# A change to a kernel

A Trainium2 kernel in Tile. Each change is traced through the code before it is run; then its result is given, and at the end why.

## The inputs

From the reference program:

~~~python
D_MODEL = 1024
BATCH = 1
SEQ = 256
DEPTH = 2
DEC_BATCH = 8
DEC_SEQ = 8
PAST_LEN = 2048
PAGE_SIZE = 128
N_META = 16
GLA_HEADS = 4
GLA_DK = D_MODEL // 2 // GLA_HEADS
GLA_DV = D_MODEL // GLA_HEADS
GLA_KEY = GLA_HEADS * GLA_DK
GLA_VAL = GLA_HEADS * GLA_DV
GATE_RANK = 16
GATE_TAU = 16.0
CHUNK = 64
CONV_CH = D_MODEL
CONV_WIDTH = 31
D_FF = 2816
EPS = 1e-6
SPLITS = (GLA_KEY, GLA_KEY, GLA_VAL, GLA_VAL, GATE_RANK, 2 * CONV_CH, D_MODEL, D_MODEL)
D_IN = GLA_KEY * 2 + GLA_VAL * 2 + GATE_RANK + 2 * CONV_CH + 2 * D_MODEL
kernel_name = "gla_conformer_conv_macaron_decode_step"
_first_inputs = setup_inputs
_narrow_inputs = setup_inputs
~~~

The reference program's inputs, by name, type and shape:

~~~text
x_prompt: float32 [1, 256, 1024]
x_sample: float32 [8, 8, 1024]
state_gla: float32 [2, 8, 4, 128, 256]
cache_conv: float32 [2, 8, 30, 1024]
meta_tokens: float32 [16, 1024]
norm_ffn1: float32 [2, 1024]
w_ffn1_gate: float32 [2, 1024, 2816]
w_ffn1_up: float32 [2, 1024, 2816]
w_ffn1_down: float32 [2, 2816, 1024]
norm_mix: float32 [2, 1024]
w_in: float32 [2, 1024, 7184]
w_decay_up: float32 [2, 16, 512]
b_decay: float32 [2, 512]
gla_norm: float32 [2, 1024]
w_dw: float32 [2, 31, 1024]
b_dw: float32 [2, 1024]
conv_norm: float32 [2, 1024]
w_pw: float32 [2, 1024, 1024]
w_out: float32 [2, 1024, 1024]
norm_ffn2: float32 [2, 1024]
w_ffn2_gate: float32 [2, 1024, 2816]
w_ffn2_up: float32 [2, 1024, 2816]
w_ffn2_down: float32 [2, 2816, 1024]
norm_final: float32 [1024]
~~~

## The kernel

This version passes the check below.

~~~python
from contextlib import ExitStack
import numpy as np
import concourse.bass as bass
import concourse.tile as tile
from concourse import mybir
from concourse._compat import with_exitstack
F32 = mybir.dt.float32
F32R = mybir.dt.float32r
U32 = mybir.dt.uint32
AF = mybir.ActivationFunctionType
ALU = mybir.AluOpType
D = 1024
KB = D // 128
DEPTH = 2
META = 16
SEQ = 256
NS = 8
LS = 8
NSAMP = NS * LS
T = SEQ + NSAMP + META
TY = SEQ + NSAMP
TP = 384
PROMPT = META + SEQ
FF = 2816
FB = FF // 128
HEADS = 4
DK = 128
DV = 256
RANK = 16
TAPS = 31
HIST = TAPS - 1
EPS = 1e-6
TAU = 16.0
UP = HIST + PROMPT
US = HIST + LS
UW = UP + NS * US
CHUNK = 128
HALF = CHUNK // 2
NCH = SEQ // CHUNK
O_Q, O_K, O_V, O_G, O_LR = 0, 512, 1024, 2048, 3072
O_A = O_LR + RANK
O_GA = O_A + D
O_MA = O_GA + D
O_MB = O_MA + D
V_F1, V_MIX, V_GLA, V_CN, V_F2, V_BDW = 0, 16, 32, 48, 64, 80
V_FIN = 96
V_DW = 104
NV = V_DW + DEPTH * KB * TAPS
C_ID = 0
C_SEQ = 128
C_CUM = C_SEQ + NS
TAIL = NSAMP + META
N_CUM = 2 * CHUNK + 2 * TAIL
NC_CONST = C_CUM + N_CUM
V_WIDTH = (352, 344, 344)
V_OFF = (0, 336, 680)
def weight_plan():
    plan = []
    for l in range(DEPTH):
        plan += [("gu", l, 1, i) for i in range(2 * FB)]
        plan += [("dn", l, 1, i) for i in range(4 * KB)]
        plan += [("glu", l, 0, i) for i in range(6)]
        plan += [("v", l, O_V, i) for i in range(12)]
        plan += [("glu", l, 0, i) for i in range(6, 2 * KB)]
        plan += [("in", l, O_Q, i) for i in range(4)]
        plan += [("in", l, O_K, i) for i in range(4)]
        plan += [("in", l, O_G, i) for i in range(8)]
        plan += [("in", l, O_MA, i) for i in range(8)]
        plan += [("in", l, O_MB, i) for i in range(8)]
        plan += [("pw", l, 0, i) for i in range(8)]
        plan += [("out", l, 0, i) for i in range(8)]
        plan += [("gu", l, 2, i) for i in range(2 * FB)]
        plan += [("dn", l, 2, i) for i in range(4 * KB)]
    return plan
DN_CUT = (0, 6, 11, 17, 22)
def piece_shape(kind, i):
    if kind == "dn":
        return DN_CUT[i % 4 + 1] - DN_CUT[i % 4], 128
    if kind == "v":
        return KB // 4, V_WIDTH[i // 4]
    return KB, 128
class Clocked:
    def __init__(self, eng, add):
        self.eng = eng
        self.add = add
    def __getattr__(self, name):
        fn = getattr(self.eng, name)
        def call(*args, **kw):
            out = kw["out"] if "out" in kw else args[0]
            n = 1
            for x in out.shape[1:]:
                n *= x
            self.add(n * {"reciprocal": 6.25}.get(name, 1.04) + 110.0)
            return fn(*args, **kw)
        return call
@with_exitstack
def trunk_kernel(ctx, tc, wts, x_in, vecs, consts, masks, wdecay, cache, state,
                 y_out, sp_out, ss_out, u_out):
    nc = tc.nc
    PE, ACT, POOL, SP = nc.tensor, nc.scalar, nc.gpsimd, nc.sync
    clock = {"pe": 0.0, "dve": 0.0}
    def dve_time(t):
        clock["dve"] += t
    DVE = Clocked(nc.vector, dve_time)
    def mm(out, a, b, start, stop):
        n = 1
        for x in b.shape[1:]:
            n *= x
        clock["pe"] += (n / 2.4 + 2.5) * (4 if b.dtype == F32 else 1)
        PE.matmul(out, a, b, start=start, stop=stop)
    cst = ctx.enter_context(tc.tile_pool(name="cst", bufs=1))
    wpool = ctx.enter_context(tc.tile_pool(name="wts", bufs=2))
    tmp = ctx.enter_context(tc.tile_pool(name="tmp", bufs=2))
    psum = ctx.enter_context(tc.tile_pool(name="psum", bufs=4, space=bass.MemoryType.PSUM))
    h = cst.tile([128, KB, T], F32, name="h")
    xh = cst.tile([128, KB, TP], F32R, name="xh")
    xl = cst.tile([128, KB, TP], F32R, name="xl")
    u = cst.tile([128, KB, UW], F32, name="u")
    vec = cst.tile([128, NV], F32, name="vec")
    con = cst.tile([128, NC_CONST], F32, name="con")
    msk = cst.tile([128, 3 * 128], U32, name="msk")
    ones_d = cst.tile([128, 128], F32, name="ones_d")
    ones_v = cst.tile([128, 128], F32, name="ones_v")
    eps = cst.tile([128, 1], F32, name="eps")
    one = cst.tile([128, 1], F32, name="one")
    scratch = cst.tile([128, 1], F32, name="scratch")
    probs = [cst.tile([128, 3, 128], F32, name=f"probs{i}") for i in range(2)]
    ident = con[:, C_ID:C_ID + 128]
    seqm = con[:, C_SEQ:C_SEQ + NS]
    def vcol(base, l, b, n=KB):
        return vec[:, base + l * n + b:base + l * n + b + 1]
    def bank(name, tag="mm", bufs=4):
        return psum.tile([128, 512], F32, tag=tag, name=name, bufs=bufs)
    def row(name, bufs=2, dt=F32):
        return tmp.tile([128, T], dt, tag=name, name=name, bufs=bufs)
    def grp(g):
        return slice(g * 128, (g + 1) * 128)
    class Weights:
        RAW = 4
        SPLIT = 5
        LEAD = 3
        def __init__(self):
            self.plan = weight_plan()
            self.raw = {}
            self.hl = {}
            self.loaded = 0
            self.split_to = 0
            self.at = -1
            self.off = [0]
            for kind, _, _, i in self.plan:
                nk, nw = piece_shape(kind, i)
                self.off.append(self.off[-1] + 128 * nk * nw)
        def load(self, upto):
            while self.loaded <= min(upto, len(self.plan) - 1):
                i = self.loaded
                nk, nw = piece_shape(self.plan[i][0], self.plan[i][3])
                t = wpool.tile([128, 1024], F32, tag="raw", name=f"raw{i}", bufs=self.RAW)
                SP.dma_start(t[:, :nk * nw], wts[self.off[i]:self.off[i + 1]].rearrange("(p c) -> p c", p=128))
                self.raw[i] = t
                self.loaded += 1
        def split(self, upto):
            while self.split_to <= min(upto, len(self.plan) - 1):
                i = self.split_to
                kind = self.plan[i][0]
                nk, nw = piece_shape(kind, self.plan[i][3])
                self.load(i)
                raw = self.raw.pop(i)[:, :nk * nw]
                wh = wpool.tile([128, 1024], F32R, tag="wh", name=f"wh{i}", bufs=self.SPLIT)
                wl = wpool.tile([128, 1024], F32R, tag="wl", name=f"wl{i}", bufs=self.SPLIT)
                ACT.copy(wh[:, :nk * nw], raw)
                eng = DVE if kind in ("gu", "dn", "out") else POOL
                eng.tensor_tensor(out=wl[:, :nk * nw], in0=raw, in1=wh[:, :nk * nw].bitcast(F32), op=ALU.subtract)
                self.hl[i] = [t[:, :nk * nw].rearrange("p (k c) -> p k c", k=nk) for t in (wh, wl)]
                self.split_to += 1
        def use(self, kind):
            self.at += 1
            i = self.at
            assert self.plan[i][0] == kind, (self.plan[i], kind)
            self.split(i + self.LEAD)
            self.load(self.split_to + self.RAW - 1)
            return self.hl.pop(i)
    W = Weights()
    tasks = []
    filler = [None]
    def fill():
        if filler[0] is not None and clock["dve"] + 7000.0 < clock["pe"]:
            if next(filler[0], 0) == 0:
                filler[0] = None
    def tick():
        task = tasks.pop(0) if tasks else None
        if task is not None:
            task()
        fill()
    def mm3(out, w, a, k, start, stop, n, wk=None):
        wk = k if wk is None else wk
        wh, wl = w[0][:, wk], w[1][:, wk]
        ah, al = a[0][:, k, 0:n], a[1][:, k, 0:n]
        mm(out[:, 0:n], wh, ah, start, False)
        mm(out[:, 0:n], wh, al, False, False)
        mm(out[:, 0:n], wl, ah, False, stop)
    X = (xh, xl)
    def proj(out, w, a, n=T):
        for k in range(KB):
            mm3(out, w, a, k, k == 0, k == KB - 1, n)
            tick()
    def proj_pair(o0, o1, w0, w1, a, n=T, ready=KB - 1):
        for o, w in ((o0, w0), (o1, w1)):
            for k in range(ready):
                mm3(o, w, a, k, k == 0, False, n)
        for k in range(ready, KB):
            for o, w in ((o0, w0), (o1, w1)):
                mm3(o, w, a, k, False, k == KB - 1, n)
    class Norm:
        def __init__(self):
            self.sum = None
            self.last = None
        def add(self, src, n=T, eng=POOL):
            if self.sum is None:
                self.sum = tmp.tile([128, TP], F32, tag="ssum", name="ssum", bufs=2)
                POOL.memset(self.sum[:, n:TP], 0.0)
                ACT.activation(self.sum[:, 0:n], src, AF.Square)
            else:
                sq = row("sq", bufs=2)
                ACT.activation(sq[:, 0:n], src, AF.Square)
                eng.tensor_tensor(out=self.sum[:, 0:n], in0=self.sum[:, 0:n], in1=sq[:, 0:n], op=ALU.add)
        def rstd(self, ones, n=T):
            return self.inverse(self.mean_sqrt(ones, n), n)
        def add_last(self, src, n=T):
            self.last = row("sq", bufs=2)
            ACT.activation(self.last[:, 0:n], src, AF.Square)
        def mean_sqrt(self, ones, n=T):
            ps = bank("nrm", "aux", 2)
            mm(ps[:, 0:n], ones, self.sum[:, 0:n], True, self.last is None)
            if self.last is not None:
                mm(ps[:, 0:n], ones, self.last[:, 0:n], False, True)
            sd = row("sd", bufs=1)
            ACT.activation(sd[:, 0:n], ps[:, 0:n], AF.Sqrt, bias=eps)
            return sd
        def inverse(self, sd, n=T):
            r = row("rstd", bufs=2)
            DVE.reciprocal(r[:, 0:n], sd[:, 0:n])
            return r
    def emit_x(b, gcol, norm, n=T, add=True):
        src = h[:, b, 0:n]
        ACT.activation(xh[:, b, 0:n], src, AF.Identity, scale=gcol)
        DVE.scalar_tensor_tensor(out=xl[:, b, 0:n], in0=src, scalar=gcol, in1=xh[:, b, 0:n].bitcast(F32),
                                 op0=ALU.mult, op1=ALU.subtract)
        if add:
            norm.add(src, n)
    def ffn(norm, next_block, n=T, ready=KB - 1, aside=None):
        rstd = None
        with tc.tile_pool(name="ffn", bufs=1, reuse_waits="tile") as fp:
            ah = fp.tile([128, FB, T], F32R, name="act_hi")
            al = fp.tile([128, FB, T], F32R, name="act_lo")
            for j in range(FB):
                pg = bank("pg", *(("mm", 4), ("cv", 1))[j % 3 == 2])
                pu = bank("pu", *(("mm", 4), ("cs", 1))[j % 3 == 2])
                w0 = W.use("gu")
                if j == 8 and aside is not None:
                    aside()
                if j == 0:
                    w1 = W.use("gu")
                    proj_pair(pg, pu, w0, w1, X, n, ready)
                    rstd = norm.rstd(ones_d, n)
                else:
                    proj(pg, w0, X, n)
                DVE.tensor_tensor(out=pg[:, 0:n], in0=pg[:, 0:n], in1=rstd[:, 0:n], op=ALU.mult)
                s = row("gate", bufs=2)
                ACT.activation(s[:, 0:n], pg[:, 0:n], AF.Silu)
                if j:
                    w1 = W.use("gu")
                    proj(pu, w1, X, n)
                DVE.tensor_tensor(out=pu[:, 0:n], in0=pu[:, 0:n], in1=rstd[:, 0:n], op=ALU.mult)
                DVE.tensor_tensor(out=pu[:, 0:n], in0=pu[:, 0:n], in1=s[:, 0:n], op=ALU.mult)
                ACT.copy(ah[:, j, 0:n], pu[:, 0:n])
                DVE.tensor_tensor(out=al[:, j, 0:n], in0=pu[:, 0:n], in1=ah[:, j, 0:n].bitcast(F32),
                                  op=ALU.subtract)
            ACT.activation(scratch, eps, AF.Sqrt)
            for m in range(KB):
                pd = bank("pd")
                for q in range(4):
                    w = W.use("dn")
                    for k in range(DN_CUT[q], DN_CUT[q + 1]):
                        mm3(pd, w, (ah, al), k, k == 0, k == FB - 1, n, k - DN_CUT[q])
                DVE.scalar_tensor_tensor(out=h[:, m, 0:n], in0=pd[:, 0:n], scalar=0.5, in1=h[:, m, 0:n],
                                         op0=ALU.mult, op1=ALU.add)
                next_block(m)
    def u_sample(b):
        return u[:, b, UP:UW].rearrange("p (s w) -> p s w", s=NS)
    def mixer(l, norm, next_block):
        last = l == DEPTH - 1
        n = TY if last else T
        skip = META if last else 0
        clock["pe"] = clock["dve"] = 0.0
        mx, gl, kx = ExitStack(), ExitStack(), ExitStack()
        mp = mx.enter_context(tc.tile_pool(name="mix", bufs=1, reuse_waits="tile"))
        gp = gl.enter_context(tc.tile_pool(name="gla", bufs=1, reuse_waits="tile"))
        kp = kx.enter_context(tc.tile_pool(name="key", bufs=1, reuse_waits="tile"))
        lah = mp.tile([128, 3, 512], F32R, tag="wg", name="lah")
        lal = mp.tile([128, 3, 512], F32R, tag="sb", name="lal")
        qt = gp.tile([128, HEADS, T], F32, name="qt")
        kt = gp.tile([128, HEADS, TP], F32, name="kt")
        kuT = gp.tile([128, 4, HEADS * DK], F32, name="kuT")
        v = gp.tile([128, 3, HEADS * DV], F32, name="v")
        dec = gp.tile([128, HEADS, 2 * NCH + NS], F32, name="dec")
        rT = gp.tile([128, 3], F32, name="rT")
        alr = kp.tile([128, TP], F32R, name="alr")
        wds = kp.tile([128, 512], F32R, name="wds")
        wdec = kp.tile([128, 512], F32, tag="la", name="wdec", bufs=3)
        wdr = kp.tile([128, 512], F32R, tag="la", name="wdr", bufs=3)
        lr = kp.tile([128, 3, RANK], F32, name="lr")
        la = {}
        cum = kp.tile([128, N_CUM], F32R, name="cum")
        lrs = kp.tile([128, 3, 128], F32, name="lrs")
        ku = kp.tile([128, HEADS, TP], F32, name="ku")
        ACT.dma_start(wdec, wdecay[l])
        for t in (kt, ku):
            POOL.memset(t[:, :, T:TP], 0.0)
        POOL.memset(lrs, 0.0)
        for c in (RANK, 64 + RANK):
            POOL.memset(lrs[:, :, c:c + 1], 1.0)
        ACT.copy(cum, con[:, C_CUM:])
        ACT.copy(wds[0:64], wdec[0:64])
        ACT.copy(wdr[64:128], wdec[64:128])
        POOL.tensor_tensor(out=wds[64:128], in0=wdec[64:128], in1=wdr[64:128].bitcast(F32), op=ALU.subtract)
        POOL.memset(kuT[0:64, 3], 0.0)
        cnorm = Norm()
        ready = [0]
        def conv_gen():
            for b in range(KB):
                while b >= ready[0]:
                    yield 1
                acc = bank("acc", "cv", 1)
                acs = bank("acs", "cs", 1)
                us = u_sample(b)
                accs = acs[:, 0:NSAMP].rearrange("p (s w) -> p s w", s=NS)
                for i in range(TAPS):
                    wcol = vec[:, V_DW + (l * KB + b) * TAPS + i:V_DW + (l * KB + b) * TAPS + i + 1]
                    for o, src in ((acc[:, skip:PROMPT], u[:, b, skip + i:PROMPT + i]), (accs, us[:, :, i:i + LS])):
                        if i == 0:
                            DVE.tensor_scalar(out=o, in0=src, scalar1=wcol, scalar2=vcol(V_BDW, l, b),
                                              op0=ALU.mult, op1=ALU.add)
                        else:
                            DVE.scalar_tensor_tensor(out=o, in0=src, scalar=wcol, in1=o, op0=ALU.mult, op1=ALU.add)
                    if i == TAPS - 1:
                        ACT.copy(u[:, b, 0:SEQ], acc[:, META:PROMPT])
                        ACT.copy(u[:, b, SEQ:TY], acs[:, 0:NSAMP])
                        if not last:
                            ACT.copy(u[:, b, TY:T], acc[:, 0:META])
                        cnorm.add(u[:, b, 0:n], n)
                    yield 1
        conv = conv_gen()
        def decay_lr():
            for c in (0, 64):
                ACT.copy(lrs[:, :, c:c + RANK].bitcast(F32R), lr)
            POOL.tensor_tensor(out=lrs[:, :, 32:32 + RANK], in0=lr, in1=lrs[:, :, 0:RANK], op=ALU.subtract)
        def decay_alr():
            pt = bank("plr", "aux", 2)
            for g in range(3):
                PE.transpose(pt[:, grp(g)], lrs[:, g], ident)
                clock["pe"] += 108.0
            ACT.copy(alr, pt[:, :TP])
        pz = {}
        def decay_z(g):
            pz[g] = bank("pz", *(("aux", 2) if g < 2 else ("mm", 4)))
            mm(pz[g], alr[:, grp(g)], wds, True, True)
            la[g] = kp.tile([128, 512], F32, tag="la", name="la", bufs=3)
            ACT.activation(la[g], pz[g], AF.Abs)
        def decay_exp():
            for g in range(3):
                ACT.activation(la[g], la[g], AF.Exp, scale=-1.0)
        def decay_ln():
            for g in range(3):
                ACT.activation(la[g], la[g], AF.Ln, bias=one)
        def decay_min(g):
            DVE.scalar_tensor_tensor(out=la[g], in0=pz[g], scalar=0.0, in1=la[g], op0=ALU.min, op1=ALU.subtract)
        def decay_split(g):
            ACT.copy(lah[:, g], la[g])
            POOL.tensor_tensor(out=lal[:, g], in0=la[g], in1=lah[:, g].bitcast(F32), op=ALU.subtract)
        def cumulate(out, hd, g):
            hs = slice(hd * DK, (hd + 1) * DK)
            m = cum[:, 0:2 * CHUNK] if g < NCH else cum[:, 2 * CHUNK:N_CUM]
            mm(out, lah[:, g, hs], m, True, False)
            mm(out, lal[:, g, hs], m, False, True)
        def decay_prompt(hd):
            pb = bank("pb", "aux", 2)
            for g in range(NCH):
                cumulate(pb[:, 2 * g * CHUNK:2 * (g + 1) * CHUNK], hd, g)
            v4 = pb.rearrange("p (g x c) -> p g x c", g=NCH, x=2)
            for dst, x, sign in ((qt, 0, 1.0), (kt, 0, -1.0), (ku, 1, 1.0)):
                ACT.activation(dst[:, hd, 0:SEQ].rearrange("p (g c) -> p g c", g=NCH), v4[:, :, x], AF.Exp,
                               scale=sign / TAU)
            ACT.activation(dec[:, hd, 0:2 * NCH], pb[:, CHUNK - 1::CHUNK], AF.Exp, scale=1.0 / TAU)
        def decay_tail(h0):
            pb = bank("pbt", "aux", 2)
            for e in range(2):
                cumulate(pb[:, 2 * e * TAIL:2 * (e + 1) * TAIL], h0 + e, NCH)
            v4 = pb[:, 0:4 * TAIL].rearrange("p (h x c) -> p h x c", h=2, x=2)
            hh = slice(h0, h0 + 2)
            for dst, x, sign in ((qt, 0, 1.0), (kt, 0, -1.0), (ku, 1, 1.0)):
                ACT.activation(dst[:, hh, SEQ:T], v4[:, :, x], AF.Exp, scale=sign / TAU)
            ACT.activation(dec[:, hh, 2 * NCH:], v4[:, :, 0, LS - 1:NSAMP:LS], AF.Exp, scale=1.0 / TAU)
        def decay_end():
            POOL.memset(ku[:, :, CHUNK - 1:SEQ:CHUNK], 1.0)
        def v_proj(i):
            nw = V_WIDTH[i]
            pv = [bank("pv") for _ in range(3)]
            for c in range(4):
                wh, wl = W.use("v")
                for g in range(3):
                    for k in range(2):
                        kk = 2 * c + k
                        mm(pv[g][:, :nw], xh[:, kk, grp(g)], wh[:, k], kk == 0, False)
                        mm(pv[g][:, :nw], xl[:, kk, grp(g)], wh[:, k], False, False)
                        mm(pv[g][:, :nw], xh[:, kk, grp(g)], wl[:, k], False, kk == KB - 1)
                        tick()
            nv = nw - (RANK if i == 0 else 0)
            if i == 0:
                for g in range(3):
                    ACT.activation(lr[:, g], pv[g][:, nv:nw], AF.Identity, scale=rT[:, g:g + 1])
            for g in range(3):
                ACT.activation(v[:, g, V_OFF[i]:V_OFF[i] + nv], pv[g][:, :nv], AF.Identity, scale=rT[:, g:g + 1])
        shared = {}
        def glu_block(j):
            pa, pg = bank("pa"), bank("pga")
            w0 = W.use("glu")
            if j == 0:
                w1 = W.use("glu")
                proj_pair(pg, pa, w0, w1, X)
                shared["rstd"] = norm.rstd(ones_d)
                pt = bank("rT", "aux", 2)
                for g in range(3):
                    mm(pt[:, g:g + 1], norm.sum[:, grp(g)], ones_d[:, 0:1], True, True)
                sT = tmp.tile([128, 3], F32, tag="sT", name="sT", bufs=1)
                ACT.activation(sT, pt[:, 0:3], AF.Sqrt, bias=eps)
                DVE.reciprocal(rT, sT)
            else:
                proj(pg, w0, X)
            DVE.tensor_tensor(out=pg[:, :T], in0=pg[:, :T], in1=shared["rstd"], op=ALU.mult)
            s = row("gate", bufs=2)
            ACT.activation(s, pg[:, :T], AF.Sigmoid)
            if j:
                w1 = W.use("glu")
                proj(pa, w1, X)
            DVE.tensor_tensor(out=pa[:, :T], in0=pa[:, :T], in1=shared["rstd"], op=ALU.mult)
            DVE.tensor_tensor(out=u[:, j, HIST:HIST + META], in0=pa[:, TY:T], in1=s[:, TY:T], op=ALU.mult)
            DVE.tensor_tensor(out=u[:, j, HIST + META:UP], in0=pa[:, :SEQ], in1=s[:, :SEQ], op=ALU.mult)
            DVE.tensor_tensor(
                out=u_sample(j)[:, :, HIST:US],
                in0=pa[:, SEQ:TY].rearrange("p (s w) -> p s w", s=NS),
                in1=s[:, SEQ:TY].rearrange("p (s w) -> p s w", s=NS), op=ALU.mult)
            SP.dma_start(u_out[l, j], u[:, j])
            ready[0] = j + 1
            if j == 0:
                filler[0] = conv
        for j in range(3):
            glu_block(j)
        rstd = shared["rstd"]
        v_proj(0)
        at = {0: decay_lr, 6: decay_alr, 14: decay_exp, 18: decay_ln, 70: decay_end}
        for g in range(3):
            at.update({10 + g: lambda g=g: decay_z(g), 24 + g: lambda g=g: decay_min(g),
                       32 + 2 * g: lambda g=g: decay_split(g)})
        for hd in range(HEADS):
            at[48 + 3 * hd] = lambda hd=hd: decay_prompt(hd)
        at.update({60: lambda: decay_tail(0), 64: lambda: decay_tail(2)})
        tasks.extend([at.get(k) for k in range(71)])
        v_proj(1)
        v_proj(2)
        for j in range(3, KB):
            glu_block(j)
        assert not tasks
        for hd in range(HEADS):
            pq = bank("pq")
            proj(pq, W.use("in"), X, n)
            DVE.scalar_tensor_tensor(out=pq[:, 0:n], in0=pq[:, 0:n], scalar=DK ** -0.5, in1=rstd[:, 0:n],
                                     op0=ALU.mult, op1=ALU.mult)
            DVE.tensor_tensor(out=qt[:, hd, 0:n], in0=pq[:, 0:n], in1=qt[:, hd, 0:n], op=ALU.mult)
        def transposes(hd):
            pt = bank("ptr", "aux", 2)
            for g in range(3):
                PE.transpose(pt[:, grp(g)], ku[:, hd, grp(g)], ident)
                clock["pe"] += 108.0
            hs = slice(hd * DK, (hd + 1) * DK)
            ACT.copy(kuT[:, 0:3, hs], pt[:, :384].rearrange("p (g d) -> p g d", g=3))
            ACT.copy(kuT[64:128, 3, hs], pt[64:128, grp(2)])
        for hd in range(HEADS):
            pk = bank("pk")
            proj(pk, W.use("in"), X)
            DVE.tensor_tensor(out=pk[:, :T], in0=pk[:, :T], in1=rstd, op=ALU.mult)
            DVE.tensor_tensor(out=kt[:, hd, :T], in0=pk[:, :T], in1=kt[:, hd, :T], op=ALU.mult)
            DVE.tensor_tensor(out=ku[:, hd, :T], in0=pk[:, :T], in1=ku[:, hd, :T], op=ALU.mult)
            tasks.extend([None] * (7 if hd else 17) + [lambda hd=hd: transposes(hd)])
        def gate_block(b, fn, dst):
            pg = bank("pgate")
            proj(pg, W.use("in"), X, n)
            DVE.tensor_tensor(out=pg[:, 0:n], in0=pg[:, 0:n], in1=rstd[:, 0:n], op=ALU.mult)
            if dst is not None:
                ACT.activation(dst[:, b, 0:n], pg[:, 0:n], fn)
            else:
                s = row("gate", bufs=2)
                ACT.activation(s[:, 0:n], pg[:, 0:n], fn)
                POOL.tensor_tensor(out=wg[:, b, 0:n], in0=wg[:, b, 0:n], in1=s[:, 0:n], op=ALU.mult)
        wg = mp.tile([128, KB, T], F32, tag="wg", name="wg")
        sb = mp.tile([128, KB, T], F32, tag="sb", name="sb")
        gate_block(0, AF.Silu, wg)
        gate_block(1, AF.Silu, wg)
        gate_block(2, AF.Silu, wg)
        while tasks:
            tick()
        kx.close()
        hp = gl.enter_context(tc.tile_pool(name="heads", bufs=1, reuse_waits="tile"))
        s0 = {}
        def load_s0(i):
            if i < 2 * HEADS:
                t = hp.tile([128, NS // 2, DV], F32, tag="s0", name="s0", bufs=3)
                SP.dma_start(t, state[l, i // 2, i % 2])
                s0[i] = t
        for i in range(3):
            load_s0(i)
        def scores(hd, st):
            ps = bank("sc")
            for g in range(3):
                e = min((g + 1) * 128, n)
                mm(ps[:, g * 128:e], kt[:, hd, grp(g)], qt[:, hd, g * 128:e], True, True)
            DVE.copy_predicated(probs[hd % 2].rearrange("p g c -> p (g c)")[:, :n], msk[:, :n], ps[:, :n])
        def prompt_state(hd, st, part):
            ks = slice(hd * DK, (hd + 1) * DK)
            vs = slice(hd * DV, (hd + 1) * DV)
            pu = bank("upd", "aux", 2)
            if part == 0:
                sp = st["sp"] = hp.tile([128, 2 * NCH, DV], F32, tag="sp", name="sp", bufs=1)
                mm(pu[:, 0:DV], kuT[:, 3, ks], v[:, 2, vs], True, True)
                ACT.activation(sp[:, 0], pu[:, 0:DV], AF.Identity, scale=dec[:, hd, 1:2])
                return
            sp = st["sp"]
            for g in range(NCH):
                mm(pu[:, g * DV:(g + 1) * DV], kuT[:, g, ks], v[:, g, vs], True, True)
            for g in range(NCH):
                if g:
                    ACT.activation(sp[:, 2 * g], sp[:, 2 * g - 1], AF.Identity, scale=dec[:, hd, 2 * g + 1:2 * g + 2])
                DVE.scalar_tensor_tensor(out=sp[:, 2 * g + 1], in0=sp[:, 2 * g], scalar=dec[:, hd, 2 * g:2 * g + 1],
                                         in1=pu[:, g * DV:(g + 1) * DV], op0=ALU.mult, op1=ALU.add)
            SP.dma_start(sp_out[l, hd], sp[:, 2 * NCH - 1])
        def prompt_out(hd, st, vb):
            sp = st["sp"]
            pr = probs[hd % 2]
            o = st["o", vb] = bank("o")
            vs = slice(hd * DV + vb * 128, hd * DV + (vb + 1) * 128)
            ss = slice(vb * 128, (vb + 1) * 128)
            for g in range(NCH):
                mm(o[:, grp(g)], v[:, g, vs], pr[:, g], True, False)
                mm(o[:, grp(g)], sp[:, 2 * g, ss], qt[:, hd, grp(g)], False, True)
            mm(o[:, SEQ:n], v[:, 2, vs], pr[:, 2, 0:n - SEQ], True, False)
        def mask_ku(hd, st):
            km = st["km"] = hp.tile([64, NS, DK], F32, tag="km", name="km", bufs=1)
            src = kuT[0:64, 2, hd * DK:(hd + 1) * DK]
            POOL.tensor_tensor(out=km, in0=src.unsqueeze(1).to_broadcast([64, NS, DK]),
                               in1=seqm[0:64].unsqueeze(2).to_broadcast([64, NS, DK]), op=ALU.mult)
        def sample_out(hd, st, half, vb):
            t = s0[2 * hd + half]
            for i in range(NS // 2):
                s = half * (NS // 2) + i
                cs = slice(SEQ + s * LS, SEQ + (s + 1) * LS)
                mm(st["o", vb][:, cs], t[:, i, vb * 128:(vb + 1) * 128], qt[:, hd, cs], False, s == NS - 1)
        def sample_state(hd, st, p):
            km = st["km"]
            pus = [bank("upds", "aux", 2) for _ in range(2)]
            for e in range(2):
                for half in range(2):
                    s = half * (NS // 2) + 2 * p + e
                    r = slice(32 * half, 32 * half + 32)
                    mm(pus[half][:, e * DV:(e + 1) * DV], km[r, s], v[r, 2, hd * DV:(hd + 1) * DV], True, True)
            for half in range(2):
                t = s0[2 * hd + half]
                for e in range(2):
                    i = 2 * p + e
                    s = half * (NS // 2) + i
                    DVE.scalar_tensor_tensor(out=t[:, i], in0=t[:, i], scalar=dec[:, hd, 2 * NCH + s:2 * NCH + s + 1],
                                             in1=pus[half][:, e * DV:(e + 1) * DV], op0=ALU.mult, op1=ALU.add)
            if p == 1:
                for half in range(2):
                    SP.dma_start(ss_out[l, hd, half], s0.pop(2 * hd + half))
                    load_s0(2 * hd + half + 3)
        def head_evict(hd, st):
            ot = st["ot"] = hp.tile([128, 2, T], F32, tag="ot", name="ot", bufs=1)
            st["n"] = Norm()
            for vb in range(2):
                ACT.copy(ot[:, vb, 0:n], st["o", vb][:, 0:n])
                st["n"].add(ot[:, vb, 0:n], n)
        def head_norm_a(hd, st):
            st["sd"] = st["n"].mean_sqrt(ones_v, n)
        def head_norm_b(hd, st):
            r = st["n"].inverse(st["sd"], n)
            ot = st["ot"]
            for vb in range(2):
                b = 2 * hd + vb
                DVE.scalar_tensor_tensor(out=ot[:, vb, 0:n], in0=ot[:, vb, 0:n], scalar=vcol(V_GLA, l, b),
                                         in1=r[:, 0:n], op0=ALU.mult, op1=ALU.mult)
                POOL.tensor_tensor(out=wg[:, b, 0:n], in0=wg[:, b, 0:n], in1=ot[:, vb, 0:n], op=ALU.mult)
        hs = [{} for _ in range(HEADS)]
        def head_start(hd):
            st = hs[hd]
            return {0: lambda: (scores(hd, st), mask_ku(hd, st)), 1: lambda: prompt_state(hd, st, 0),
                    2: lambda: prompt_state(hd, st, 1)}
        def head_tasks(hd):
            st = hs[hd]
            at = {
                0: lambda: prompt_out(hd, st, 0),
                3: lambda: prompt_out(hd, st, 1),
                7: lambda: sample_out(hd, st, 0, 0),
                9: lambda: sample_out(hd, st, 0, 1),
                11: lambda: sample_out(hd, st, 1, 0),
                13: lambda: (sample_out(hd, st, 1, 1), head_evict(hd, st)),
                15: lambda: sample_state(hd, st, 0),
                18: lambda: sample_state(hd, st, 1),
            }
            if hd:
                at[5] = lambda: head_norm_a(hd - 1, hs[hd - 1])
                at[10] = lambda: head_norm_b(hd - 1, hs[hd - 1])
            if hd + 1 < HEADS:
                at.update({21 + k: f for k, f in head_start(hd + 1).items()})
            else:
                at[23] = lambda: head_norm_a(hd, st)
                at[28] = lambda: head_norm_b(hd, st)
            return [at.get(k) for k in range(29)]
        at = head_start(0)
        tasks.extend([at.get(k) for k in range(9)])
        for hd in range(HEADS):
            tasks.extend(head_tasks(hd))
        for b in range(3, KB):
            gate_block(b, AF.Silu, wg)
        for b in range(KB):
            gate_block(b, AF.Sigmoid, None)
        cn = {}
        def conv_norm_a():
            cn["sd"] = cnorm.mean_sqrt(ones_d, n)
        def conv_norm_b():
            cn["r"] = cnorm.inverse(cn["sd"], n)
        def conv_scale(b):
            cb = u[:, b, 0:n]
            DVE.scalar_tensor_tensor(out=cb, in0=cb, scalar=vcol(V_CN, l, b), in1=cn["r"][:, 0:n],
                                     op0=ALU.mult, op1=ALU.mult)
        def conv_act():
            for b in range(KB):
                ACT.activation(u[:, b, 0:n], u[:, b, 0:n], AF.Silu)
        def conv_split(b):
            cb = u[:, b, 0:n]
            ACT.copy(cn["ch"][:, b, 0:n], cb)
            DVE.tensor_tensor(out=cn["cl"][:, b, 0:n], in0=cb, in1=cn["ch"][:, b, 0:n].bitcast(F32), op=ALU.subtract)
        for b in range(KB):
            if b == 2:
                while next(conv, 0):
                    pass
                filler[0] = None
                while tasks:
                    tick()
                gl.close()
                lp = mx.enter_context(tc.tile_pool(name="late", bufs=1, reuse_waits="tile"))
                cn["ch"] = lp.tile([128, KB, T], F32R, name="ch")
                cn["cl"] = lp.tile([128, KB, T], F32R, name="cl")
                mh = lp.tile([128, KB, T], F32R, name="mh")
                ml = lp.tile([128, KB, T], F32R, name="ml")
                tasks.extend([None] * 7 + [conv_norm_a, None, None, None, conv_norm_b, None, None])
                for c in range(KB):
                    tasks.extend([lambda c=c: conv_scale(c), None])
                tasks.append(conv_act)
                for c in range(KB):
                    tasks.append(lambda c=c: conv_split(c))
            gate_block(b, AF.Sigmoid, sb)
        while tasks:
            tick()
        C = (cn["ch"], cn["cl"])
        def merge(b, pp):
            DVE.tensor_tensor(out=pp[:, 0:n], in0=pp[:, 0:n], in1=sb[:, b, 0:n], op=ALU.mult)
            DVE.tensor_tensor(out=pp[:, 0:n], in0=pp[:, 0:n], in1=wg[:, b, 0:n], op=ALU.add)
            ACT.copy(mh[:, b, 0:n], pp[:, 0:n])
            DVE.tensor_tensor(out=ml[:, b, 0:n], in0=pp[:, 0:n], in1=mh[:, b, 0:n].bitcast(F32),
                              op=ALU.subtract)
        p0, p1 = bank("pw"), bank("pw")
        w0, w1 = W.use("pw"), W.use("pw")
        proj_pair(p0, p1, w0, w1, C, n)
        merge(0, p0)
        merge(1, p1)
        for b in range(2, KB):
            pp = bank("pw")
            proj(pp, W.use("pw"), C, n)
            merge(b, pp)
        def residual(b, po):
            DVE.tensor_tensor(out=h[:, b, 0:n], in0=po[:, 0:n], in1=h[:, b, 0:n], op=ALU.add)
            next_block(b)
        M = (mh, ml)
        p0, p1 = bank("po"), bank("po")
        w0, w1 = W.use("out"), W.use("out")
        proj_pair(p0, p1, w0, w1, M, n)
        residual(0, p0)
        residual(1, p1)
        for b in range(2, KB):
            po = bank("po")
            proj(po, W.use("out"), M, n)
            residual(b, po)
        mx.close()
    with tc.manual_schedule():
        SP.dma_start(vec[:, :V_DW], vecs[:, :V_DW])
        SP.dma_start(h[:, 0:2], x_in[:, 0:2])
        W.load(1)
        SP.dma_start(h[:, 2:5], x_in[:, 2:5])
        SP.dma_start(h[:, 5:KB], x_in[:, 5:KB])
        W.load(W.RAW - 1)
        DVE.memset(eps, EPS)
        DVE.memset(ones_d, 1.0 / D)
        DVE.memset(ones_v, 1.0 / DV)
        ACT.activation(scratch, eps, AF.Square)
        DVE.memset(one, 1.0)
        for p in probs:
            DVE.memset(p, 0.0)
        def block_to(base, l, n=T):
            nm = Norm()
            return nm, (lambda b: emit_x(b, vcol(base, l, b), nm, n))
        def side_loads(l):
            ACT.dma_start(u, cache[l])
            if l == 0:
                SP.dma_start(con, consts)
                SP.dma_start(msk, masks)
                SP.dma_start(vec[:, V_DW:], vecs[:, V_DW:])
                zero = tmp.tile([128, KB], F32, tag="zero", name="zero", bufs=1)
                DVE.memset(zero, 0.0)
                for t in (xh, xl):
                    ACT.copy(t[:, :, T:TP], zero.unsqueeze(2).to_broadcast([128, KB, TP - T]))
        norm = Norm()
        for b in range(KB):
            emit_x(b, vcol(V_F1, 0, b), norm, add=False)
            if b == 1:
                W.split(1)
        W.split(2)
        for b in range(KB):
            norm.add(h[:, b], eng=DVE)
        for l in range(DEPTH):
            n = TY if l == DEPTH - 1 else T
            nxt, to = block_to(V_MIX, l)
            ffn(norm, to, ready=KB - 1 if l else 2, aside=lambda: side_loads(l))
            norm = nxt
            nxt, to = block_to(V_F2, l, n)
            mixer(l, norm, to)
            norm = nxt
            if l + 1 < DEPTH:
                nxt, to = block_to(V_F1, l + 1)
            else:
                nxt = Norm()
                to = lambda b, nm=nxt: (nm.add if b < KB - 1 else nm.add_last)(h[:, b, 0:TY], TY)
            ffn(norm, to, n)
            norm = nxt
        r = norm.rstd(ones_d, TY)
        for b in range(KB):
            DVE.scalar_tensor_tensor(out=h[:, b, 0:TY], in0=h[:, b, 0:TY], scalar=vec[:, V_FIN + b:V_FIN + b + 1],
                                     in1=r[:, 0:TY], op0=ALU.mult, op1=ALU.mult)
            SP.dma_start(y_out[:, b], h[:, b, 0:TY])
def kernel(**inputs):
    import concourse.bacc as bacc
    from concourse.bass_utils import run_bass_kernel_spmd
    a = {k: np.asarray(v) for k, v in inputs.items()}
    f32 = np.float32
    def blocks(w):
        k, n = w.shape
        return w.reshape(k // 128, 128, n).transpose(1, 0, 2)
    win = [blocks(a["w_in"][l]) for l in range(DEPTH)]
    sq = {("pw", l): blocks(a["w_pw"][l]) for l in range(DEPTH)}
    sq.update({("out", l): blocks(a["w_out"][l]) for l in range(DEPTH)})
    ffw = {(l, f, x): blocks(a[f"w_ffn{f}_{x}"][l])
           for l in range(DEPTH) for f in (1, 2) for x in ("gate", "up", "down")}
    flat = []
    for kind, l, off, i in weight_plan():
        nk, nw = piece_shape(kind, i)
        if kind == "gu":
            src = ffw[l, off, ("gate", "up")[i % 2]][:, :, i // 2 * 128:(i // 2 + 1) * 128]
        elif kind == "dn":
            m, c = divmod(i, 4)
            src = ffw[l, off, "down"][:, DN_CUT[c]:DN_CUT[c + 1], m * 128:(m + 1) * 128]
        elif kind == "glu":
            o = (O_GA, O_A)[i % 2] + i // 2 * 128
            src = win[l][:, :, o:o + 128]
        elif kind == "v":
            m, c = divmod(i, 4)
            ks = slice(c * nk, (c + 1) * nk)
            src = win[l][:, ks, off + V_OFF[m]:off + (V_OFF + (HEADS * DV,))[m + 1]]
            if m == 0:
                src = np.concatenate([src, win[l][:, ks, O_LR:O_LR + RANK]], axis=2)
        elif kind == "in":
            src = win[l][:, :, off + i * nw:off + (i + 1) * nw]
        else:
            src = sq[kind, l][:, :, i * nw:(i + 1) * nw]
        assert src.shape == (128, nk, nw)
        flat.append(src.reshape(-1))
    wts = np.concatenate(flat)
    tok = np.concatenate([a["x_prompt"][0], a["x_sample"].reshape(NSAMP, D), a["meta_tokens"]], axis=0)
    x_in = np.ascontiguousarray(tok.T.reshape(KB, 128, T).transpose(1, 0, 2))
    def cols(v):
        return v.reshape(-1, 128).T
    vecs = np.empty((128, NV), f32)
    for base, name in ((V_F1, "norm_ffn1"), (V_MIX, "norm_mix"), (V_GLA, "gla_norm"), (V_CN, "conv_norm"),
                       (V_F2, "norm_ffn2"), (V_BDW, "b_dw")):
        vecs[:, base:base + 16] = cols(a[name])
    vecs[:, V_FIN:V_FIN + 8] = cols(a["norm_final"])
    vecs[:, V_DW:] = a["w_dw"].reshape(DEPTH, TAPS, KB, 128).transpose(3, 0, 2, 1).reshape(128, -1)
    consts = np.zeros((128, NC_CONST), f32)
    consts[:, C_ID:C_ID + 128] = np.eye(128, dtype=f32)
    pos = np.arange(CHUNK)
    src_pos, dst_pos = pos[:, None], pos[None, :]
    cumw = consts[:, C_CUM:]
    cumw[:, 0:CHUNK] = (np.where((src_pos >= HALF) & (src_pos <= dst_pos), 1, 0)
                        - np.where((src_pos < HALF) & (src_pos > dst_pos), 1, 0))
    cumw[:, CHUNK:2 * CHUNK] = src_pos > dst_pos
    cumw[:, 2 * CHUNK - 1] = pos < HALF
    for lo, c in [(i * LS, LS) for i in range(NS)] + [(NSAMP, META)]:
        r = slice(lo, lo + c)
        cumw[r, 2 * CHUNK + lo:2 * CHUNK + lo + c] = src_pos[:c] <= dst_pos[:, :c]
        cumw[r, 2 * CHUNK + TAIL + lo:2 * CHUNK + TAIL + lo + c] = src_pos[:c] > dst_pos[:, :c]
    for s in range(NS):
        consts[s * LS:(s + 1) * LS, C_SEQ + s] = 1
    tri = np.triu(np.ones((CHUNK, CHUNK), np.uint32))
    masks = np.zeros((128, 3, 128), np.uint32)
    for g in range(NCH):
        masks[:, g] = tri
    masks[64:64 + META, 2, 64:64 + META] = tri[:META, :META]
    for s in range(NS):
        r = slice(s * LS, (s + 1) * LS)
        masks[r, 2, r] = tri[:LS, :LS]
    wdec = np.zeros((DEPTH, 128, HEADS * DK), f32)
    for c in (0, 32, 64):
        wdec[:, c:c + RANK] = a["w_decay_up"]
    for c in (0, 64):
        wdec[:, c + RANK] = a["b_decay"]
    cache = np.zeros((DEPTH, 128, KB, UW), f32)
    cc = a["cache_conv"].reshape(DEPTH, NS, HIST, KB, 128).transpose(0, 4, 3, 1, 2)
    cache[:, :, :, UP:].reshape(DEPTH, 128, KB, NS, US)[...] = 0
    cview = cache[:, :, :, UP:].reshape(DEPTH, 128, KB, NS, US).copy()
    cview[..., :HIST] = cc
    cache[:, :, :, UP:] = cview.reshape(DEPTH, 128, KB, NS * US)
    state = np.ascontiguousarray(
        a["state_gla"].reshape(DEPTH, 2, NS // 2, HEADS, DK, DV).transpose(0, 3, 1, 4, 2, 5))
    feeds = {
        "wts": wts, "x_in": x_in, "vecs": vecs,
        "consts": consts, "masks": masks.reshape(128, 384), "wdecay": wdec, "cache": cache, "state": state,
    }
    outs = {
        "y": (128, KB, TY), "sp": (DEPTH, HEADS, DK, DV),
        "ss": (DEPTH, HEADS, 2, DK, NS // 2, DV), "u": (DEPTH, KB, 128, UW),
    }
    nc = bacc.Bacc("TRN2", target_bir_lowering=False, num_devices=1)
    args = [nc.dram_tensor(f"in_{k}", v.shape, mybir.dt.from_np(v.dtype), kind="ExternalInput").ap()
            for k, v in feeds.items()]
    args += [nc.dram_tensor(f"out_{k}", s, F32, kind="ExternalOutput").ap() for k, s in outs.items()]
    with tile.TileContext(nc) as tc:
        trunk_kernel(tc, *args)
    res = run_bass_kernel_spmd(nc, [{f"in_{k}": v for k, v in feeds.items()}], core_ids=[0]).results[0]
    y = np.asarray(res["out_y"]).transpose(2, 1, 0).reshape(TY, D)
    ub = np.asarray(res["out_u"])
    up = ub[:, :, :, UP - HIST:UP].transpose(0, 3, 1, 2).reshape(DEPTH, 1, HIST, D)
    us = ub[:, :, :, UP:].reshape(DEPTH, KB, 128, NS, US)[..., US - HIST:]
    us = us.transpose(0, 3, 4, 1, 2).reshape(DEPTH, NS, HIST, D)
    sp = np.asarray(res["out_sp"]).reshape(DEPTH, 1, HEADS, DK, DV)
    ss = np.asarray(res["out_ss"]).transpose(0, 2, 4, 1, 3, 5).reshape(DEPTH, NS, HEADS, DK, DV)
    c = np.ascontiguousarray
    return (c(y[:SEQ].reshape(1, SEQ, D)), c(y[SEQ:].reshape(NS, LS, D)), c(sp), c(up), c(ss), c(us))
~~~

## The check

Each version is built for the chip and then run in the instruction-level simulator with its race detector on. The run must end, and the outputs must be finite and agree with the reference within bounds. A version can fail by a data race, a semaphore race, a deadlock, NaN or inf, wrong values, a read of memory that it has not written, or a refusal by the build. The simulator fills memory that was never written with NaN and refuses most reads of bytes that still belong to an earlier tile. Tile gives a tile its slot at its first write; tiles of one tag take their slots in the order in which the code first writes them, while other ready work may be reordered; a deadlock over slots is found when the kernel is built. The race detector takes semaphore waits and drains, with what follows from them, as order. Queue order serves between TensorE's matmuls and transposes, except in the row-tile case below; on another engine it does not order a compute instruction's write after an earlier compute instruction's read, whatever the distance. It also counts as data races, when nothing orders them, two engines on one PSUM bank and 32-partition quadrant, reads included; two matmuls from different row tiles of one tiling mode into one bank and quadrant; and two Pool instructions in which different Q7 cores both read or both write the same 16 partitions, the cores being counted from each operand's start partition. A wait on an engine's compute instruction covers its earlier compute instructions. Most reads of SBUF or PSUM bytes last written under another tensor's name are refused, padding included.

## Change 1, to the kernel above

~~~diff
--- before.py
+++ after.py
@@ -51,7 +51,8 @@
 C_CUM = C_SEQ + NS
 TAIL = NSAMP + META
 N_CUM = 2 * CHUNK + 2 * TAIL
-NC_CONST = C_CUM + N_CUM
+C_PLACE = C_CUM + N_CUM
+NC_CONST = C_PLACE + NSAMP
 V_WIDTH = (352, 344, 344)
 V_OFF = (0, 336, 680)
 def weight_plan():
@@ -127,6 +128,7 @@
     probs = [cst.tile([128, 3, 128], F32, name=f"probs{i}") for i in range(2)]
     ident = con[:, C_ID:C_ID + 128]
     seqm = con[:, C_SEQ:C_SEQ + NS]
+    place = con[:, C_PLACE:C_PLACE + NSAMP]
     def vcol(base, l, b, n=KB):
         return vec[:, base + l * n + b:base + l * n + b + 1]
     def bank(name, tag="mm", bufs=4):
@@ -319,7 +321,7 @@
         POOL.memset(lrs, 0.0)
         for c in (RANK, 64 + RANK):
             POOL.memset(lrs[:, :, c:c + 1], 1.0)
-        ACT.copy(cum, con[:, C_CUM:])
+        ACT.copy(cum, con[:, C_CUM:C_CUM + N_CUM])
         ACT.copy(wds[0:64], wdec[0:64])
         ACT.copy(wdr[64:128], wdec[64:128])
         POOL.tensor_tensor(out=wds[64:128], in0=wdec[64:128], in1=wdr[64:128].bitcast(F32), op=ALU.subtract)
@@ -516,6 +518,9 @@
                 t = hp.tile([128, NS // 2, DV], F32, tag="s0", name="s0", bufs=3)
                 SP.dma_start(t, state[l, i // 2, i % 2])
                 s0[i] = t
+        qz = [hp.tile([128, 2 * (128 + LS)], F32, name=f"qz{i}") for i in range(2)]
+        for t in qz:
+            POOL.memset(t, 0.0)
         for i in range(3):
             load_s0(i)
         def scores(hd, st):
@@ -557,12 +562,22 @@
             src = kuT[0:64, 2, hd * DK:(hd + 1) * DK]
             POOL.tensor_tensor(out=km, in0=src.unsqueeze(1).to_broadcast([64, NS, DK]),
                                in1=seqm[0:64].unsqueeze(2).to_broadcast([64, NS, DK]), op=ALU.mult)
-        def sample_out(hd, st, half, vb):
-            t = s0[2 * hd + half]
-            for i in range(NS // 2):
-                s = half * (NS // 2) + i
-                cs = slice(SEQ + s * LS, SEQ + (s + 1) * LS)
-                mm(st["o", vb][:, cs], t[:, i, vb * 128:(vb + 1) * 128], qt[:, hd, cs], False, s == NS - 1)
+        def spread_q(hd):
+            v4 = qz[hd % 2].rearrange("p (h x) -> p h x", h=2)[:, :, 0:128].rearrange("p h (j c) -> p h j c", c=32)
+            POOL.tensor_copy(out=v4[:, :, :, 0:LS],
+                             in_=qt[:, hd, SEQ:TY].rearrange("p (h j t) -> p h j t", h=2, t=LS))
+        def sample_out(hd, st):
+            po = bank("pso", "aux", 2)
+            for half in range(2):
+                for j in range(NS // 2):
+                    c = 32 * (half * (NS // 2) + j)
+                    mm(po[32 * j:32 * j + 32, 0:DV], qz[hd % 2][:, c:c + 32], s0[2 * hd + half][:, j],
+                       half == 0, half == 1)
+            st["os"] = hp.tile([128, DV], F32, tag="os", name="os", bufs=1)
+            ACT.copy(st["os"], po[:, 0:DV])
+        def sample_place(hd, st):
+            for vb in range(2):
+                mm(st["o", vb][:, SEQ:TY], st["os"][:, vb * 128:(vb + 1) * 128], place, False, True)
         def sample_state(hd, st, p):
             km = st["km"]
             pus = [bank("upds", "aux", 2) for _ in range(2)]
@@ -601,17 +616,15 @@
         hs = [{} for _ in range(HEADS)]
         def head_start(hd):
             st = hs[hd]
-            return {0: lambda: (scores(hd, st), mask_ku(hd, st)), 1: lambda: prompt_state(hd, st, 0),
+            return {0: lambda: (scores(hd, st), spread_q(hd), mask_ku(hd, st)), 1: lambda: prompt_state(hd, st, 0),
                     2: lambda: prompt_state(hd, st, 1)}
         def head_tasks(hd):
             st = hs[hd]
             at = {
                 0: lambda: prompt_out(hd, st, 0),
                 3: lambda: prompt_out(hd, st, 1),
-                7: lambda: sample_out(hd, st, 0, 0),
-                9: lambda: sample_out(hd, st, 0, 1),
-                11: lambda: sample_out(hd, st, 1, 0),
-                13: lambda: (sample_out(hd, st, 1, 1), head_evict(hd, st)),
+                6: lambda: sample_out(hd, st),
+                11: lambda: (sample_place(hd, st), head_evict(hd, st)),
                 15: lambda: sample_state(hd, st, 0),
                 18: lambda: sample_state(hd, st, 1),
             }
@@ -806,7 +819,7 @@
     consts[:, C_ID:C_ID + 128] = np.eye(128, dtype=f32)
     pos = np.arange(CHUNK)
     src_pos, dst_pos = pos[:, None], pos[None, :]
-    cumw = consts[:, C_CUM:]
+    cumw = consts[:, C_CUM:C_CUM + N_CUM]
     cumw[:, 0:CHUNK] = (np.where((src_pos >= HALF) & (src_pos <= dst_pos), 1, 0)
                         - np.where((src_pos < HALF) & (src_pos > dst_pos), 1, 0))
     cumw[:, CHUNK:2 * CHUNK] = src_pos > dst_pos
@@ -817,6 +830,10 @@
         cumw[r, 2 * CHUNK + TAIL + lo:2 * CHUNK + TAIL + lo + c] = src_pos[:c] > dst_pos[:, :c]
     for s in range(NS):
         consts[s * LS:(s + 1) * LS, C_SEQ + s] = 1
+    for s in range(NS):
+        for t in range(LS):
+            half, j = divmod(s, NS // 2)
+            consts[32 * j + LS * half + t, C_PLACE + s * LS + t] = 1
     tri = np.triu(np.ones((CHUNK, CHUNK), np.uint32))
     masks = np.zeros((128, 3, 128), np.uint32)
     for g in range(NCH):
~~~

### Trace

1. The diff, in order.
 - Constants: `C_PLACE = C_CUM + N_CUM`, and `NC_CONST` grows by 64 columns, so `con` and the host `consts` widen from 552 to 616.
 - `place`: a view of `con`, columns 552:616.
 - `cum` copy: the source is now bounded at `C_CUM + N_CUM`.
 - `qz`: two tiles of [128, 272] F32 in pool `heads`, zeroed by Pool.
 - `spread_q`: a Pool copy from `qt` into `qz`.
 - `sample_out`: eight matmuls into one `aux` bank, in four partition quadrants, then an ACT copy to a new `os` tile, [128, 256] F32, in `heads`.
 - `sample_place`: one matmul per `vb` into the open `o` bank.
 - `head_start` and `head_tasks`: `spread_q` in slot 0, `sample_out` at 6, `sample_place` with evict at 11; the four old calls are gone.
 - Host: `cumw` is bounded, and the placement ones are written.

2. Constants. `C_CUM` = 128 + 8 = 136. `TAIL` = 80, so `N_CUM` = 256 + 160 = 416 and `C_PLACE` = 552. `cum` is [128, 416], and `con[:, C_CUM:C_CUM + N_CUM]` is 416 wide, so the shapes match. On the host `cumw` is a view of the same 416 columns; its highest column is 256 + 80 + 80 = 416 exclusive. `SP.dma_start(con, consts)` writes all 616 columns, so `place` is written under the name `con` in `side_loads(0)`, well before the mixer. This closes.

3. `spread_q` index walk. `qz` has 2 × 136 columns. The view takes x = 0..127 of each h and cuts it into four runs of 32; the write covers the first 8 of each run. h = 0 writes columns 32j..32j+7. h = 1 writes 136+32j..143+32j. The input `qt[:, hd, SEQ:TY]` is 64 columns viewed as (2, 4, 8), so sample s = 4h + j. Both sides have shape [128, 2, 4, 8], three free dims. All operands are SBUF, legal for Pool.

4. Do the windows read the right places? In `sample_out`, c = 32·(4·half + j).
 - half 0, j = 0: columns 0:32, query at offsets 0..7, the rest zero.
 - half 0, j = 3: 96:128, query at 96..103.
 - half 1, j = 0: 128:160, query at 136..143, so offsets 8..15. Columns 128..135 are zero from the memset.
 - half 1, j = 3: 224:256, query at 232..239.
 The output row for sample (half, j), token t is therefore 32j + 8·half + t. The host sets `consts[32 * j + LS * half + t, C_PLACE + s * LS + t] = 1`, the same row. Rows 16..31 of each quadrant are zero products, finite. The nonzero columns are the same for every head, so a refill two heads later leaves no stale query. This closes.

5. Accumulation in `po`. Each output is 32 partitions × 256 fp32 columns, 1 KiB of one bank. The half-0 matmul has start, the half-1 matmul does not. The Trainium skill's PSUM page says the clear covers the bank in the quadrants written, so start on quadrant j leaves the others alone. Order in quadrant 0: start with half 0, then add half 1; the same in quadrant 3. The contraction is 128 rows in every case, so there is one row tile and four column tiles; queue order serves. Output starts of 0, 32, 64 and 96 are the legal column positions. The lhsT slice is [128, 32] and the rhs [128, 256], both F32.

6. Accumulation in `o`. `prompt_out` last runs `mm(o[:, SEQ:n], ..., True, False)`, which sets the bits of columns 256..n. `sample_place` then adds onto 256:320 with start False. `os[:, vb*128:...]` is [128, 128] and `place` [128, 64], giving [128, 64] = dv by token. The orientation matches `ot`. No start on that bank comes in between, since each `vb` has its own bank. This closes.

7. Ordering. `s0` for both halves is needed at slot 6. Head 0 uses 0 and 1; head 1 uses 2 and 3, where 3 is loaded after head 0's slot 18, before head 1's slot 6. `sample_state` updates `s0` at slots 15 and 18, after the reads in code, so Tile sees a write after a read. `qt` is final after the Q projections. The Pool memset of `qz` and the Pool copy start at partition 0 with the same core mapping. `pso` takes one of two `aux` slots and is released by the ACT copy; its neighbours `upd`, `nrm` and `upds` are all consumed by work already emitted near them, so no cycle appears.

8. Space. New in `heads`: 2 × 1088 + 1024 = 3200 bytes per partition, and 256 in `con`. Does it fit? The live pools at that point, in bytes per partition:
 - `cst`: h 10752, xh and xl 24576, u 8·606·4 = 19392, vec 2400, con 2464, msk 1536, ones 1024, three small tiles about 96, probs 3072. Total 65312.
 - `wts`: (4 + 5 + 5) × 4096 = 57344.
 - `tmp`: ssum 3072, sq 2688, sd 1344, rstd 2688, gate 2688, zero and sT about 64. Total 12544.
 - `mix`: tags `wg` and `sb` at the larger tile, 2 × 10752 = 21504.
 - `gla`: qt 5376, kt 6144, kuT 8192, v 12288, dec 192, rT about 32. Total 32224.
 Sum so far: 65312 + 57344 + 12544 + 21504 + 32224 = 188928.
 - `heads`: s0 3 × 4096 = 12288, sp 4096, km 4096, ot 2688, qz 2176, os 1024. Total 26368.
 Grand total 215296.

9. The limit. The Trainium skill's SBUF page gives 224 KiB active less 16 KiB of descriptor scratch, about 208 KiB, which is 212992 bytes. The new total is 2304 bytes over. The count for the passing kernel is 215296 − 3456 = 211840, which fits with 1152 to spare, so it agrees with the passing code. Padding of the small tiles can only add.

10. Can any of it overlap? `kx.close()` has already freed `key`; `gl` is still open because `v`, `kuT`, `qt`, `kt` and `dec` are read by the heads. `heads` is entered on `gl`, so it stands on top of `gla`. `qz` and `os` carry their own names and share no tag with another tile. Every other pool named is open for the whole mixer or the whole kernel.

11. Other peaks. With `key` (alr 1536, wds 2048, la 6144, lr 192, cum 1664, lrs 1536, ku 6144 = 19264) the total is 208192, inside. `late` gives 65312 + 57344 + 12544 + 21504 + 43008 = 199712, inside. `ffn` gives 135200 + 59136 = 194336, inside. Only the `heads` phase overflows.

12. Weighing. The arithmetic of the new sample path, its windows, placement, accumulation flags and order all close. The one fault found is the SBUF total at `heads`, 215296 against 212992 bytes, met when the pool is placed, before anything runs. The remaining doubt is the exact usable figure, which the skill gives as approximate. The forecast is a build refusal for lack of space.

Verdict before the run: the build refuses it (chance of passing: 17 in 100).

### Result

The version was refused by the build.

~~~text
ValueError: Not enough space for pool "heads" with 25.75 kb per partition, max_allocated=0 in MemoryType.SB. There was 23.34375 kb per partition left
  Pool allocated at kernel.py:514
  line 871, in kernel: trunk_kernel(tc, *args)
~~~

## Trying a fix

Steps 8, 9 and 12 found this overflow. Pool "heads" wants 25.75 kb, the 26368 bytes counted there, against 23.34375 kb left, 23904 bytes. A repair must free 2464 bytes; `qz` and `os` add 3200, and dead space in `kt` and tag "sp" can hold both.

~~~diff
--- before.py
+++ after.py
@@ -519,7 +519,4 @@
                 SP.dma_start(t, state[l, i // 2, i % 2])
                 s0[i] = t
-        qz = [hp.tile([128, 2 * (128 + LS)], F32, name=f"qz{i}") for i in range(2)]
-        for t in qz:
-            POOL.memset(t, 0.0)
         for i in range(3):
             load_s0(i)
@@ -564,5 +561,7 @@
                                in1=seqm[0:64].unsqueeze(2).to_broadcast([64, NS, DK]), op=ALU.mult)
         def spread_q(hd):
-            v4 = qz[hd % 2].rearrange("p (h x) -> p h x", h=2)[:, :, 0:128].rearrange("p h (j c) -> p h j c", c=32)
+            qz = kt[:, hd, 0:2 * (128 + LS)]
+            POOL.memset(qz, 0.0)
+            v4 = qz.rearrange("p (h x) -> p h x", h=2)[:, :, 0:128].rearrange("p h (j c) -> p h j c", c=32)
             POOL.tensor_copy(out=v4[:, :, :, 0:LS],
                              in_=qt[:, hd, SEQ:TY].rearrange("p (h j t) -> p h j t", h=2, t=LS))
@@ -572,7 +571,7 @@
                 for j in range(NS // 2):
                     c = 32 * (half * (NS // 2) + j)
-                    mm(po[32 * j:32 * j + 32, 0:DV], qz[hd % 2][:, c:c + 32], s0[2 * hd + half][:, j],
+                    mm(po[32 * j:32 * j + 32, 0:DV], kt[:, hd, c:c + 32], s0[2 * hd + half][:, j],
                        half == 0, half == 1)
-            st["os"] = hp.tile([128, DV], F32, tag="os", name="os", bufs=1)
+            st["os"] = hp.tile([128, DV], F32, tag="sp", name="os", bufs=1)
             ACT.copy(st["os"], po[:, 0:DV])
         def sample_place(hd, st):
~~~

The pool falls to 23168 bytes, 736 under what was left. `scores` is the last reader of `kt[:, hd]`, whose 384 columns hold the 272 needed. `prompt_out` finishes with `sp` by slot 3, `os` lives from slot 6 to 11, and the next `sp` comes at 22, so no slot cycle appears. The remaining risk is a hidden fault: matmul outputs starting at partition 96, or the starts in four quadrants of one bank. Chance of passing: 80 in 100.

The patched version passed the check.

The run confirms that the smaller pool fits and that the sample path passes, including matmul outputs starting at partition 96; it was not run on a chip. The patch cures the fault by releasing bytes. It gives up the two standing zeroed buffers: each head clears its `kt` columns once `scores` has read them, and `os` waits for the last readers of `sp`, its output DMA included. No other place shows the slip.

## Why change 1 failed

The deciding rule is that a pool must fit in what the pools still open leave. `heads` is placed while `gla` and `mix` are open, since `gl.close()` comes only at block 2 of the last gate loop, and the widened `con` takes 256 bytes more of what is left. Before the change 24160 bytes were left for 23168; that spare of 992 protected the passing kernel.

On a chip. The build refuses this version, so no program exists and nothing reaches a chip.

The trace in hindsight. The forecast was right, and steps 8 and 9 decided it: the `heads` total of 26368 agrees with the message exactly. Step 9's "2304 bytes over" is false; the message gives 2464. Its "1152 to spare" is likewise 992. Both are off by 160 bytes, because step 8's sum and the approximate limit leave 24064 for the pool, not 23904; the message does not say whether padding or the limit accounts for this. The failing version never ran its values and ordering. The patched version keeps the windows, placement and accumulation flags of steps 3 to 6, with the spread queries now in `kt`, and a clear for each head takes the place of step 4's standing zeros. The trace named no second fault, and none appeared.

To carry over. When a change adds tiles to a pool opened over other live pools, total every pool open at that point in bytes, including widened constants. When a repair reuses a single-slot tag or a dead part of a live tile, check that the last read of the old contents is written before the first write of the new.
